# Vector engine's attention pipeline: when the low part of each head's output is cut, and where the attention step sits in the key-value up-projection slab

A Trainium2 kernel in raw Bass, reviewed for correctness before it was run.

## The reference

~~~python
import jax, jax.numpy as jnp
from jax import lax
import numpy as np
D_MODEL = 1024
BATCH = 1
SEQ = 256
DEPTH = 1
D_RNN = 1024
RNN_BLOCKS = 8
RNN_BW = D_RNN // RNN_BLOCKS
CONV_W = 4
LRU_C = 8.0
N_HEADS = 8
HEAD_DIM = 128
D_ATTN = N_HEADS * HEAD_DIM
MOBA_BLOCK = 256
MOBA_TOPK = 3
Q_CHUNK = 32
N_BRANCH = 2
D_FF = 2816
FFN_CONV_W = 3
D_IN = 2 * D_RNN + 3 * D_ATTN + N_BRANCH * D_MODEL
EPS = 1e-6
NEG = -1e30
def rmsnorm(x, g):
    xf = x.astype(jnp.float32)
    y = xf * lax.rsqrt(jnp.mean(xf * xf, axis=-1, keepdims=True) + EPS)
    return (y * g.astype(jnp.float32)).astype(x.dtype)
def causal_dwconv(x, w, b):
    width = w.shape[0]
    s = x.shape[1]
    xp = jnp.pad(x, ((0, 0), (width - 1, 0), (0, 0)))
    y = b
    for k in range(width):
        y = y + xp[:, k:k + s] * w[k]
    return y
def rg_lru(x, w_r, b_r, w_i, b_i, lam):
    bsz, s, _ = x.shape
    xb = x.reshape(bsz, s, RNN_BLOCKS, RNN_BW)
    r = jax.nn.sigmoid(jnp.einsum('bsnc,ncd->bsnd', xb, w_r) + b_r).reshape(bsz, s, D_RNN)
    i = jax.nn.sigmoid(jnp.einsum('bsnc,ncd->bsnd', xb, w_i) + b_i).reshape(bsz, s, D_RNN)
    log_a = (-LRU_C * r.astype(jnp.float32)) * jax.nn.softplus(-lam.astype(jnp.float32))
    a = jnp.exp(log_a)
    mult = jnp.sqrt(-jnp.expm1(2.0 * log_a))
    bx = mult * (i * x).astype(jnp.float32)
    def combine(c1, c2):
        a1, b1 = c1
        a2, b2 = c2
        return a1 * a2, a2 * b1 + b2
    _, h = lax.associative_scan(combine, (a, bx), axis=1)
    return h.astype(x.dtype)
def moba_attention(q, k, v):
    bsz, nh, s, hd = q.shape
    nb = -(-s // MOBA_BLOCK)
    s_pad = nb * MOBA_BLOCK
    pad = ((0, 0), (0, 0), (0, s_pad - s), (0, 0))
    q = jnp.pad(q, pad)
    k = jnp.pad(k, pad)
    v = jnp.pad(v, pad)
    kb = k.reshape(bsz, nh, nb, MOBA_BLOCK, hd)
    vb = v.reshape(bsz, nh, nb, MOBA_BLOCK, hd)
    k_mean = jnp.mean(kb.astype(jnp.float32), axis=3)
    n_sel = min(MOBA_TOPK, nb)
    n_chunks = s_pad // Q_CHUNK
    scale = HEAD_DIM ** -0.5
    qc = q.reshape(bsz, nh, n_chunks, Q_CHUNK, hd).transpose(2, 0, 1, 3, 4)
    gather = jax.vmap(jax.vmap(lambda t, ix: t[ix]))
    def chunk_fn(args):
        ci, qi = args
        q_pos = ci * Q_CHUNK + jnp.arange(Q_CHUNK)
        own = (ci * Q_CHUNK) // MOBA_BLOCK
        gate = jnp.einsum('bhqd,bhnd->bhqn', qi.astype(jnp.float32), k_mean)
        gate = jnp.where(jnp.arange(nb) < own, gate, NEG)
        _, idx = lax.top_k(gate, n_sel)
        slot_ok = jnp.arange(n_sel) < own
        k_sel = gather(kb, idx)
        v_sel = gather(vb, idx)
        k_own = lax.dynamic_slice_in_dim(k, own * MOBA_BLOCK, MOBA_BLOCK, axis=2)
        v_own = lax.dynamic_slice_in_dim(v, own * MOBA_BLOCK, MOBA_BLOCK, axis=2)
        s_sel = jnp.einsum('bhqd,bhqnkd->bhqnk', qi, k_sel).astype(jnp.float32) * scale
        s_sel = jnp.where(slot_ok[:, None], s_sel, NEG).reshape(bsz, nh, Q_CHUNK, n_sel * MOBA_BLOCK)
        s_own = jnp.einsum('bhqd,bhkd->bhqk', qi, k_own).astype(jnp.float32) * scale
        k_pos = own * MOBA_BLOCK + jnp.arange(MOBA_BLOCK)
        s_own = jnp.where(k_pos[None, :] <= q_pos[:, None], s_own, NEG)
        p = jax.nn.softmax(jnp.concatenate([s_sel, s_own], axis=-1), axis=-1).astype(v.dtype)
        p_sel = p[..., :n_sel * MOBA_BLOCK].reshape(bsz, nh, Q_CHUNK, n_sel, MOBA_BLOCK)
        p_own = p[..., n_sel * MOBA_BLOCK:]
        return (jnp.einsum('bhqnk,bhqnkd->bhqd', p_sel, v_sel)
                + jnp.einsum('bhqk,bhkd->bhqd', p_own, v_own))
    o = lax.map(chunk_fn, (jnp.arange(n_chunks), qc))
    o = o.transpose(1, 2, 0, 3, 4).reshape(bsz, nh, s_pad, hd)[:, :, :s]
    return o
def first_inputs(seed: int = 0) -> dict:
    key = jax.random.key(seed)
    ks = jax.random.split(key, 24)
    f32 = jnp.float32
    L = DEPTH
    def nrm(k, shape, scale):
        return jax.random.normal(k, shape, f32) * scale
    a0 = jax.random.uniform(ks[9], (L, D_RNN), f32, 0.9, 0.999)
    s0 = a0 ** (1.0 / LRU_C)
    lru_lambda = jnp.log(s0) - jnp.log1p(-s0)
    return {
        "x": jax.random.normal(ks[0], (BATCH, SEQ, D_MODEL), f32),
        "norm1_g": 1.0 + nrm(ks[1], (L, D_MODEL), 0.02),
        "w_in": nrm(ks[2], (L, D_MODEL, D_IN), D_MODEL ** -0.5),
        "conv_w": nrm(ks[3], (L, CONV_W, D_RNN), CONV_W ** -0.5),
        "conv_b": nrm(ks[4], (L, D_RNN), 0.01),
        "w_r": nrm(ks[5], (L, RNN_BLOCKS, RNN_BW, RNN_BW), RNN_BW ** -0.5),
        "b_r": nrm(ks[6], (L, RNN_BLOCKS, RNN_BW), 0.01),
        "w_i": nrm(ks[7], (L, RNN_BLOCKS, RNN_BW, RNN_BW), RNN_BW ** -0.5),
        "b_i": nrm(ks[8], (L, RNN_BLOCKS, RNN_BW), 0.01),
        "lru_lambda": lru_lambda,
        "q_norm_g": 1.0 + nrm(ks[10], (L, HEAD_DIM), 0.02),
        "k_norm_g": 1.0 + nrm(ks[11], (L, HEAD_DIM), 0.02),
        "w_proj_rnn": nrm(ks[12], (L, D_RNN, D_MODEL), D_RNN ** -0.5),
        "w_proj_attn": nrm(ks[13], (L, D_ATTN, D_MODEL), D_ATTN ** -0.5),
        "w_out": nrm(ks[14], (L, D_MODEL, D_MODEL), D_MODEL ** -0.5),
        "norm2_g": 1.0 + nrm(ks[15], (L, D_MODEL), 0.02),
        "w_up": nrm(ks[16], (L, D_MODEL, D_FF), D_MODEL ** -0.5),
        "w_gate": nrm(ks[17], (L, D_MODEL, D_FF), D_MODEL ** -0.5),
        "ffn_conv_w": nrm(ks[18], (L, FFN_CONV_W, D_FF), FFN_CONV_W ** -0.5),
        "ffn_conv_b": nrm(ks[19], (L, D_FF), 0.01),
        "w_down": nrm(ks[20], (L, D_FF, D_MODEL), D_FF ** -0.5),
    }
def first_block(x, norm1_g, w_in, conv_w, conv_b, w_r, b_r, w_i, b_i, lru_lambda,
              q_norm_g, k_norm_g, w_proj_rnn, w_proj_attn, w_out, norm2_g,
              w_up, w_gate, ffn_conv_w, ffn_conv_b, w_down):
    bsz, s, _ = x.shape
    cuts = np.cumsum([D_RNN, D_RNN, D_ATTN, D_ATTN, D_ATTN])
    for l in range(DEPTH):
        h = rmsnorm(x, norm1_g[l])
        u = jnp.einsum('bsd,de->bse', h, w_in[l])
        x_rnn, g_rnn, q, k, v, g_br = jnp.split(u, list(cuts), axis=-1)
        xa = causal_dwconv(x_rnn, conv_w[l], conv_b[l])
        ya = rg_lru(xa, w_r[l], b_r[l], w_i[l], b_i[l], lru_lambda[l]) * jax.nn.gelu(g_rnn)
        q = rmsnorm(q.reshape(bsz, s, N_HEADS, HEAD_DIM), q_norm_g[l]).transpose(0, 2, 1, 3)
        k = rmsnorm(k.reshape(bsz, s, N_HEADS, HEAD_DIM), k_norm_g[l]).transpose(0, 2, 1, 3)
        v = v.reshape(bsz, s, N_HEADS, HEAD_DIM).transpose(0, 2, 1, 3)
        yb = moba_attention(q, k, v).transpose(0, 2, 1, 3).reshape(bsz, s, D_ATTN)
        gates = jax.nn.sigmoid(g_br).reshape(bsz, s, N_BRANCH, D_MODEL)
        merged = (gates[:, :, 0] * jnp.einsum('bsc,cd->bsd', ya, w_proj_rnn[l])
                  + gates[:, :, 1] * jnp.einsum('bsc,cd->bsd', yb, w_proj_attn[l]))
        x = x + jnp.einsum('bsd,de->bse', merged, w_out[l])
        h = rmsnorm(x, norm2_g[l])
        up = causal_dwconv(jnp.einsum('bsd,df->bsf', h, w_up[l]), ffn_conv_w[l], ffn_conv_b[l])
        act = jax.nn.gelu(up) * jnp.einsum('bsd,df->bsf', h, w_gate[l])
        x = x + jnp.einsum('bsf,fd->bsd', act, w_down[l])
    return x
ROPE_THETA = 10000.0
BLOCK = 128
HEAD_DIM_2 = 64
SWA_HEADS = 8
SWA_KV_HEADS = 2
SWA_GROUP = SWA_HEADS // SWA_KV_HEADS
WINDOW = 128
MLA_HEADS = 8
MLA_NOPE_DIM = 64
MLA_ROPE_DIM = 32
MLA_V_DIM = 64
MLA_QK_DIM = MLA_NOPE_DIM + MLA_ROPE_DIM
Q_LORA_RANK = 384
KV_LORA_RANK = 256
D_FF_2 = -(-8 * D_MODEL // (3 * 256)) * 256
IN_SIZES = [
    SWA_HEADS * HEAD_DIM_2,
    SWA_KV_HEADS * HEAD_DIM_2,
    SWA_KV_HEADS * HEAD_DIM_2,
    Q_LORA_RANK,
    KV_LORA_RANK,
    MLA_ROPE_DIM,
    D_MODEL,
    D_MODEL,
]
IN_WIDTH = int(sum(IN_SIZES))
IN_OFFSETS = [int(v) for v in np.cumsum(IN_SIZES)[:-1]]
def rmsnorm_2(x, g):
    xf = x.astype(jnp.float32)
    xf = xf * lax.rsqrt(jnp.mean(xf * xf, axis=-1, keepdims=True) + EPS)
    return (xf * g.astype(jnp.float32)).astype(x.dtype)
def rope_tables(seq, dim):
    inv = ROPE_THETA ** (-jnp.arange(0, dim, 2, dtype=jnp.float32) / dim)
    ang = jnp.arange(seq, dtype=jnp.float32)[:, None] * inv[None, :]
    return jnp.cos(ang)[:, None, :], jnp.sin(ang)[:, None, :]
def apply_rope(x, cos, sin):
    xf = x.astype(jnp.float32)
    x1, x2 = jnp.split(xf, 2, axis=-1)
    out = jnp.concatenate([x1 * cos - x2 * sin, x2 * cos + x1 * sin], axis=-1)
    return out.astype(x.dtype)
def swa_sink_attention(q, k, v, sinks):
    B, S = q.shape[0], q.shape[1]
    nb = S // BLOCK
    qb = q.reshape(B, nb, BLOCK, SWA_KV_HEADS, SWA_GROUP, HEAD_DIM_2)
    def band(t):
        tp = jnp.pad(t, ((0, 0), (BLOCK, 0), (0, 0), (0, 0)))
        tb = tp.reshape(B, nb + 1, BLOCK, SWA_KV_HEADS, HEAD_DIM_2)
        return jnp.concatenate([tb[:, :-1], tb[:, 1:]], axis=2)
    kw, vw = band(k), band(v)
    s = jnp.einsum('bnqhgd,bnkhd->bnhgqk', qb, kw,
                   preferred_element_type=jnp.float32) * (HEAD_DIM_2 ** -0.5)
    qi = jnp.arange(BLOCK)[:, None]
    kj = jnp.arange(2 * BLOCK)[None, :]
    diff = qi - kj + BLOCK
    band_ok = (diff >= 0) & (diff < WINDOW)
    kpos = jnp.arange(nb)[:, None] * BLOCK + kj - BLOCK
    mask = band_ok[None] & (kpos >= 0)[:, None, :]
    s = jnp.where(mask[None, :, None, None], s, -jnp.inf)
    sink = sinks.astype(jnp.float32).reshape(1, 1, SWA_KV_HEADS, SWA_GROUP, 1, 1)
    m = jnp.maximum(jnp.max(s, axis=-1, keepdims=True), sink)
    p = jnp.exp(s - m)
    denom = jnp.sum(p, axis=-1, keepdims=True) + jnp.exp(sink - m)
    p = (p / denom).astype(v.dtype)
    o = jnp.einsum('bnhgqk,bnkhd->bnqhgd', p, vw)
    return o.reshape(B, S, SWA_HEADS * HEAD_DIM_2)
def mla_attention(q_nope, q_rope, k_nope, k_rope, v):
    B, S = q_nope.shape[0], q_nope.shape[1]
    nb = S // BLOCK
    scale = MLA_QK_DIM ** -0.5
    kpos = jnp.arange(S)
    def to_blocks(t):
        return jnp.moveaxis(t.reshape(B, nb, BLOCK, *t.shape[2:]), 1, 0)
    def one_block(args):
        qn, qr, n = args
        s = (jnp.einsum('bqhd,bkhd->bhqk', qn, k_nope, preferred_element_type=jnp.float32)
             + jnp.einsum('bqhr,bkr->bhqk', qr, k_rope, preferred_element_type=jnp.float32)) * scale
        qpos = n * BLOCK + jnp.arange(BLOCK)
        causal = kpos[None, :] <= qpos[:, None]
        s = jnp.where(causal[None, None], s, -jnp.inf)
        p = jax.nn.softmax(s, axis=-1).astype(v.dtype)
        return jnp.einsum('bhqk,bkhd->bqhd', p, v)
    o = lax.map(one_block, (to_blocks(q_nope), to_blocks(q_rope), jnp.arange(nb)))
    return jnp.moveaxis(o, 0, 1).reshape(B, S, MLA_HEADS * MLA_V_DIM)
def second_inputs(seed: int = 0) -> dict:
    key = jax.random.key(seed)
    ks = jax.random.split(key, 17)
    f32 = jnp.float32
    def w(k, shape, fan_in):
        return jax.random.normal(k, shape, f32) * (fan_in ** -0.5)
    def gain(k, shape):
        return 1.0 + 0.02 * jax.random.normal(k, shape, f32)
    L = DEPTH
    return {
        "x": jax.random.normal(ks[0], (BATCH, SEQ, D_MODEL), f32),
        "mix_norm_g": gain(ks[1], (L, D_MODEL)),
        "w_in": w(ks[2], (L, D_MODEL, IN_WIDTH), D_MODEL),
        "swa_sinks": 0.5 * jax.random.normal(ks[3], (L, SWA_HEADS), f32),
        "q_norm_g": gain(ks[4], (L, Q_LORA_RANK)),
        "w_uq": w(ks[5], (L, Q_LORA_RANK, MLA_HEADS * MLA_QK_DIM), Q_LORA_RANK),
        "kv_norm_g": gain(ks[6], (L, KV_LORA_RANK)),
        "w_ukv": w(ks[7], (L, KV_LORA_RANK, MLA_HEADS * (MLA_NOPE_DIM + MLA_V_DIM)), KV_LORA_RANK),
        "w_o_swa": w(ks[8], (L, SWA_HEADS * HEAD_DIM_2, D_MODEL), SWA_HEADS * HEAD_DIM_2),
        "w_o_mla": w(ks[9], (L, MLA_HEADS * MLA_V_DIM, D_MODEL), MLA_HEADS * MLA_V_DIM),
        "w_out": w(ks[10], (L, D_MODEL, D_MODEL), D_MODEL),
        "ffn_norm_g": gain(ks[11], (L, D_MODEL)),
        "w_gate": w(ks[12], (L, D_MODEL, D_FF_2), D_MODEL),
        "w_up": w(ks[13], (L, D_MODEL, D_FF_2), D_MODEL),
        "w_down": w(ks[14], (L, D_FF_2, D_MODEL), D_FF_2),
        "final_norm_g": gain(ks[15], (D_MODEL,)),
    }
def second_block(x, mix_norm_g, w_in, swa_sinks, q_norm_g, w_uq, kv_norm_g, w_ukv,
              w_o_swa, w_o_mla, w_out, ffn_norm_g, w_gate, w_up, w_down, final_norm_g):
    B, S = x.shape[0], x.shape[1]
    cos_a, sin_a = rope_tables(S, HEAD_DIM_2)
    cos_b, sin_b = rope_tables(S, MLA_ROPE_DIM)
    for l in range(DEPTH):
        h = rmsnorm_2(x, mix_norm_g[l])
        proj = h @ w_in[l]
        qa, ka, va, q_lat, kv_lat, k_r, g_a, g_b = jnp.split(proj, IN_OFFSETS, axis=-1)
        qa = apply_rope(qa.reshape(B, S, SWA_HEADS, HEAD_DIM_2), cos_a, sin_a)
        ka = apply_rope(ka.reshape(B, S, SWA_KV_HEADS, HEAD_DIM_2), cos_a, sin_a)
        va = va.reshape(B, S, SWA_KV_HEADS, HEAD_DIM_2)
        o_a = swa_sink_attention(qa, ka, va, swa_sinks[l])
        cq = rmsnorm_2(q_lat, q_norm_g[l])
        qb = (cq @ w_uq[l]).reshape(B, S, MLA_HEADS, MLA_QK_DIM)
        q_nope, q_rope = jnp.split(qb, [MLA_NOPE_DIM], axis=-1)
        q_rope = apply_rope(q_rope, cos_b, sin_b)
        ckv = rmsnorm_2(kv_lat, kv_norm_g[l])
        kvb = (ckv @ w_ukv[l]).reshape(B, S, MLA_HEADS, MLA_NOPE_DIM + MLA_V_DIM)
        k_nope, vb = jnp.split(kvb, [MLA_NOPE_DIM], axis=-1)
        k_rope = apply_rope(k_r[:, :, None, :], cos_b, sin_b)[:, :, 0, :]
        o_b = mla_attention(q_nope, q_rope, k_nope, k_rope, vb)
        y = jax.nn.sigmoid(g_a) * (o_a @ w_o_swa[l]) + jax.nn.sigmoid(g_b) * (o_b @ w_o_mla[l])
        x = x + y @ w_out[l]
        h = rmsnorm_2(x, ffn_norm_g[l])
        x = x + (jax.nn.silu(h @ w_gate[l]) * (h @ w_up[l])) @ w_down[l]
    return rmsnorm_2(x, final_norm_g)
def setup_inputs(seed=0):
    out = dict(first_inputs(seed))
    for name, value in second_inputs(seed + 1).items():
        if name != "x":
            out[name + "_2"] = value
    return out
def reference(
    x, norm1_g, w_in, conv_w, conv_b, w_r, b_r, w_i, b_i, lru_lambda, q_norm_g, k_norm_g,
    w_proj_rnn, w_proj_attn, w_out, norm2_g, w_up, w_gate, ffn_conv_w, ffn_conv_b, w_down,
    mix_norm_g_2, w_in_2, swa_sinks_2, q_norm_g_2, w_uq_2, kv_norm_g_2, w_ukv_2, w_o_swa_2,
    w_o_mla_2, w_out_2, ffn_norm_g_2, w_gate_2, w_up_2, w_down_2, final_norm_g_2,
):
    x = first_block(
        x, norm1_g, w_in, conv_w, conv_b, w_r, b_r, w_i, b_i, lru_lambda, q_norm_g, k_norm_g,
        w_proj_rnn, w_proj_attn, w_out, norm2_g, w_up, w_gate, ffn_conv_w, ffn_conv_b, w_down,
    )
    return second_block(
        x, mix_norm_g_2, w_in_2, swa_sinks_2, q_norm_g_2, w_uq_2, kv_norm_g_2, w_ukv_2,
        w_o_swa_2, w_o_mla_2, w_out_2, ffn_norm_g_2, w_gate_2, w_up_2, w_down_2, final_norm_g_2,
    )
_drawn_inputs = setup_inputs
def setup_inputs(seed=0):
    import zlib
    import numpy as np
    out = dict(_drawn_inputs(seed))
    spreads = {}
    factors = {'norm1_g': 6.286,
     'conv_b': 3.466,
     'b_r': 8.0,
     'b_i': 8.0,
     'q_norm_g': 8.0,
     'k_norm_g': 8.0,
     'norm2_g': 3.353,
     'ffn_conv_b': 8.0,
     'mix_norm_g_2': 8.0,
     'swa_sinks_2': 165.083,
     'q_norm_g_2': 8.0,
     'kv_norm_g_2': 8.0,
     'ffn_norm_g_2': 13.455,
     'final_norm_g_2': 23.969}
    for name, (base, spread) in spreads.items():
        noise = np.random.default_rng([zlib.crc32(name.encode()), seed]).standard_normal(out[name].shape)
        drawn = base * np.exp(spread * noise) if base else spread * noise
        out[name] = __import__('jax').numpy.asarray(drawn.astype(out[name].dtype))
    for name, factor in factors.items():
        out[name] = (out[name] * factor).astype(out[name].dtype)
    return out
~~~

## The kernel before

This version passed the check below.

Parts that the change does not touch are left out, as marked.

~~~python
import numpy as np
import concourse.bass as bass
from concourse import mybir
from contextlib import ExitStack
P = 128
SEQ = 256
HALVES = SEQ // P
D = 1024
KD = D // P
FF = 2816
FT = FF // P
HEADS = 8
SLAB = 2048
WIDE = SLAB // KD
RING = 3
EPS = 1e-6
NEG = -1e30
KW = 4
FKW = 3
D_IN2 = 3488
SEQ_COLS = 1440
QLAT, KVLAT = 384, 256
OFF_KA, OFF_VA, OFF_QL, OFF_KVL, OFF_KR = 512, 640, 768, 1152, 1408
MLA_D, NOPE, ROPE, VD = 96, 64, 32, 64
PARAMS = ("norm1_g", "conv_w", "conv_b", "b_r", "b_i", "lru_lambda", "norm2_g", "mix_norm_g_2", "ffn_norm_g_2",
          "q_norm_g_2", "kv_norm_g_2", "q_norm_g", "k_norm_g", "ffn_conv_w", "ffn_conv_b")
PCOLS = (KD, KW * KD, KD, KD, KD, KD, KD, KD, KD, QLAT // P, KVLAT // P, 1, 1, FKW * FT, FT)
# ... lines 28 to 48 left out
SLABS = len(PLAN)
STEPS = FF // WIDE
S_XR, S_G, S_RI, S_Q, S_K, S_V, S_GATE, S_PR, S_PA, S_OUT = 0, 4, 8, 9, 13, 17, 21, 29, 33, 37
S_RNN = S_Q + 1
# ... lines 53 to 81 left out
GROUPS = group_plan()
GROUP_OF = {(s, i): g for g, (s, i, _) in enumerate(GROUPS)}
# ... lines 84 to 98 left out
BANK, BEFORE = bank_plan()
# ... lines 100 to 102 left out
LAG_S, LAG_E, LAG_N, LAG_PT, LAG_PV = 1, 2, 3, 4, 5
# ... lines 104 to 110 left out
STEPS_AT = [0, 2, 2, 1, 1, 1, 1, 2, 2, 2, 2, 2, 2, 1]
# ... lines 112 to 115 left out
def gate_of(s):
# ... lines 117 to 120 left out
    return None
def unit_of(step):
    if 0 <= step < HEADS:
        return step
# ... lines 125 to 127 left out
def program(nc, t):
    f32, f32r = mybir.dt.float32, mybir.dt.float32r
    ALU, ACT, AX = mybir.AluOpType, mybir.ActivationFunctionType, mybir.AxisListType.X
    with ExitStack() as ctx:
        def sb(name, shape, dt=f32):
            return ctx.enter_context(nc.sbuf_tensor(name, shape, dt))
        def sem(name):
            return ctx.enter_context(nc.semaphore(name))
# ... lines 136 to 141 left out
        X = sb("x_res", [P, KD, SEQ])
        XA = sb("xa", [P, SLAB])
        GG = sb("gg", [P, SLAB])
        VV = sb("vv", [P, SLAB])
        T0 = sb("gate0", [P, KD, SEQ])
        T1 = sb("gate1", [P, KD, SEQ])
        QK = sb("qk", [P, 2 * SLAB])
# ... lines 149 to 186 left out
        SQ = VV[:, :].rearrange("p (k n) -> p k n", k=KD)
# ... lines 188 to 216 left out
        pp = [ctx.enter_context(nc.psum_tensor(f"pp{i}", [P, 2, 512], f32)) for i in range(4)]
        ps = [pp[i // 2][:, i % 2, :] for i in range(8)]
        UP, GATE = pp[3], pp[0]
        def strip_banks(strip):
            return (ps[6], ps[7]) if strip % 2 == 0 else (ps[4], ps[5])
        PST, PSS, PSPT, PSPV, PSA, PSB = ps[2], (ps[3], ps[7]), (ps[4], ps[6]), ps[5], ps[6], ps[7]
# ... lines 223 to 258 left out
        POOL_MERGES = 2
        CQ_ROUND = ((0, 1), (2, 3), (4,))
# ... lines 261 to 370 left out
        def _(e):
# ... lines 372 to 392 left out
            def roots(n, seq):
# ... lines 394 to 396 left out
                e.activation(root[:, :], sums_banks(n)[0][:, 0:SEQ], ACT.Sqrt, bias=epst[:, :], scale=1.0 / D).then_inc(rms_root, 1)
            def att(step):
                kind_base = 0 if step < 100 else 100
                u = unit_of(step)
# ... lines 401 to 420 left out
                if u is not None:
                    e.wait_ge(aPV, u + 1)
                    rows, chunk = yb_place(u)
                    e.activation(pairs[2][0][rows, chunk, :], PSPV[rows, 0:SEQ], ACT.Copy).then_inc(aH, 1)
                u = unit_of(step - LAG_E) if step - LAG_E >= kind_base else None
                if u is not None:
                    e.wait_ge(aM, u + 1)
                    if u >= 3:
# ... lines 429 to 447 left out
            e.wait_ge(in_par, 16)
            norm_hi(0, pcol[:, G1:G1 + KD], pairs[0][0], range(KD))
            for i in range(4):
                squares(0, i)
# ... lines 452 to 455 left out
            def xa_parts(s):
                e.wait_ge(xa_ready, s + 1)
                e.activation(pairs[1][0][:, 2 * s:2 * s + 2, :], xa[:, 2 * s:2 * s + 2, :], ACT.Copy).then_inc(xa_hi, 1)
            for s in range(S_XR, S_G):
                if s == S_XR:
# ... lines 461 to 539 left out
            def merge_parts(first, n0):
                def run(i):
                    e.wait_ge(merged, n0 + i + 1)
                    e.activation(pairs[0][0][:, 2 * i:2 * i + 2, :], T0[:, 2 * i:2 * i + 2, :],
                                 ACT.Copy).then_inc(m_hi, 1)
                return run
            e.wait_ge(ya_lo, KD)
            mp = merge_parts(S_PA, 0)
            for s in range(S_GATE, FFN1):
                for step in steps_at(s):
                    att(step)
                if early_att(s):
                    pre(s + 2)
                last = s in (S_OUT - 1, FFN1 - 1)
                if not last and not early_att(s + 1):
                    pre(s + 3)
                if S_PA <= s < S_OUT:
                    mp(s - S_PA)
                if s >= S_OUT:
                    i = s - S_OUT
                    norm_hi(1, pcol[:, G2:G2 + KD], pairs[2][0], (2 * i, 2 * i + 1))
                    squares(1, i)
                if last:
# ... lines 563 to 567 left out
            def ffn(which, base, n0, func):
# ... lines 569 to 573 left out
                def post(j, pre_a, pre_b, pre_c, last=False):
                    cross(j, 0, upn[:, :, FKW - 1:] if which == 1 else cv, UP)
                    pre_a()
                    cross(j, 1, gt, GATE)
                    if not last:
                        pre_b()
                    if which == 1:
# ... lines 581 to 584 left out
                    e.activation(buf, buf, func).then_inc(f_glu, 1)
                    if not last:
                        pre_c()
                    e.wait_ge(f_act, j + (n0 + 1))
                    if not last and not (isinstance(j, int) and j == 0):
                        e.wait_ge(down_used, j + n0 // STEPS * (STEPS - 1))
                    e.activation(act_parts[last][0], actf, ACT.Copy).then_inc(f_hi, 1)
# ... lines 592 to 603 left out
            ffn(1, FFN1, 0, ACT.Gelu_apprx_tanh)
            norm_hi(2, pcol[:, MIXG:MIXG + KD], pairs[0][0], range(KD))
            for i in range(4):
                squares(2, i)
# ... lines 608 to 624 left out
            def cq_parts(r):
                e.wait_ge(cq_T, r + 1)
                for c in CQ_ROUND[r]:
                    e.activation(pairs[1][0][:, c, :], (PSA, PSPT[0], PSA)[r][:, SEQ * (c % 2):SEQ * (c % 2) + SEQ],
                                 ACT.Copy, scale=pcol[:, QLG + c:QLG + c + 1]).then_inc(cq_hi, 1)
            for s in range(S2_GA, FFN2):
                steps = steps_at(s)
                for step in steps[:1]:
                    att(step)
                if early_att(s) and not late_cut(s):
                    pre(s + 2)
                for step in steps[1:]:
                    att(step)
                if s == S2_GA + 1:
                    cq_parts(0)
# ... lines 640 to 663 left out
                if s >= S2_OUT:
                    i = s - S2_OUT
                    norm_hi(3, pcol[:, FFNG:FFNG + KD], pairs[2][0], (2 * i, 2 * i + 1))
                    squares(3, i)
                if last:
                    pre(s + 3)
                if gate_of(s - 1) is not None:
                    i = gate_of(s - 1)
                    e.wait_ge(bank_free["dve"], emptied(GROUP_OF[(s - 1, 0)])[1])
# ... lines 673 to 676 left out
                for c in range(2):
                    ins = e.activation(VV[:, 0:512], ps[2 + 2 * h + c][:, :], ACT.Square,
                                       accum_out=fin[:, 2 * h + c:2 * h + c + 1])
                    link(ins)
                link(e.activation(fin2[:, h:h + 1], fin[:, 2 * h:2 * h + 1], ACT.Identity,
                                  bias=fin[:, 2 * h + 1:2 * h + 2]))
                e.activation(fin2[:, 2 + h:3 + h], fin2[:, h:h + 1], ACT.Sqrt, bias=epst[:, :],
                             scale=1.0 / D).then_inc(fin_root, 1)
        @block.vector
        def _(e):
            count = [0]
            def link(ins):
                count[0] += 1
                ins.then_inc(dve_step, 1)
                e.wait_ge(dve_step, count[0])
            def lo(s, slot):
                e.wait_ge(hi_ready, s + 1)
                e.tensor_tensor(wlo[slot][:, :], raw[slot][:, :], whi[slot][:, :].bitcast(f32),
                                ALU.subtract).then_inc(lo_ready, 1)
            def pre(s):
                if s < SLABS:
                    lo(s, s % RING)
            def bc2(ap, n):
                return ap.unsqueeze(1).to_broadcast([P, n, SEQ])
            def norm_lo(n, gains, lo_dst, hi_src, chunks):
                for c in chunks:
                    e.wait_ge(*x_value(n, c))
                    e.wait_ge(h_hi, KD * n + c + 1)
                    e.scalar_tensor_tensor(lo_dst[:, c, :], X[:, c, :], gains[:, c:c + 1],
                                           hi_src[:, c, :].bitcast(f32), ALU.mult, ALU.subtract).then_inc(h_lo, 1)
            def inv(n, seq):
                if seq:
                    e.wait_ge(rms_root2, n // 2 + 1)
                    e.reciprocal(rstd_sq[:, :], root2[:, :]).then_inc(rstd2_ready, 1)
                e.wait_ge(rms_root, n + 1)
                e.reciprocal(rstd_bc[:, :], root[:, :]).then_inc(rstd_ready, 1)
                e.wait_ge(rstd_ready, n + 1)
            def normed(g, dst):
                e.wait_ge(group_done, g + 1)
                e.tensor_tensor(dst, ps[BANK[g]][:, :].rearrange("p (m n) -> p m n", m=2), bc2(rstd_bc[:, :], 2),
                                ALU.mult).then_inc(bank_free["dve"], 1)
            def att(step):
                kind_base = 0 if step < 100 else 100
                u, un, ul = (unit_of(step - lag) if step - lag >= kind_base else None
                             for lag in (LAG_S, LAG_N, LAG_PV))
                if un is not None:
                    e.wait_ge(aE, un + 1)
                    if 8 <= un < 16:
                        link(e.tensor_tensor(sums[:, un % 3, :], sums[:, un % 3, :], esink[:, un % 3, :], ALU.add))
                    link(e.reciprocal(rinv[:, un % 2, :], sums[:, un % 3, :]))
                    e.tensor_scalar(pr[:, un % 3, 0:P], pr[:, un % 3, 0:P], rinv[:, un % 2, 0:1], None, ALU.mult)
                    e.tensor_scalar(pr[:, un % 3, P:3 * P], pr[:, un % 3, P:3 * P], rinv[:, un % 2, 1:2], None,
                                    ALU.mult).then_inc(aN, 1)
                if u is not None:
                    e.wait_ge(aS, u + 1)
                    if u >= 2:
                        e.wait_ge(aE, u - 1)
                    link(e.tensor_tensor(sm[:, u % 2, :], PSS[u % 2][:, 0:3 * P],
                                         masks[:, 1 if 8 <= u < 16 else 0, :], ALU.add))
                    e.reduce_max(mx[:, u % 2, 0:1], sm[:, u % 2, 0:P], AX)
                    link(e.reduce_max(mx[:, u % 2, 1:2], sm[:, u % 2, P:3 * P], AX))
                    if u < 8:
                        e.tensor_tensor(nb[:, u % 3, :], mx[:, u % 2, :], cq[:, 1, :, u], ALU.mult).then_inc(aM, 1)
                    elif u < 16:
                        hd = swa_head(u)
                        e.tensor_scalar(nb[:, u % 3, :], mx[:, u % 2, :], -(64 ** -0.5), sinks[:, 1, hd:hd + 1],
                                        ALU.mult, ALU.min).then_inc(aM, 1)
                    else:
                        e.tensor_scalar(nb[:, u % 3, :], mx[:, u % 2, :], -(MLA_D ** -0.5), None,
                                        ALU.mult).then_inc(aM, 1)
                if ul is not None:
                    e.wait_ge(aH, ul + 1)
                    rows, chunk = yb_place(ul)
                    e.tensor_tensor(pairs[2][1][rows, chunk, :], PSPV[rows, 0:SEQ],
                                    pairs[2][0][rows, chunk, :].bitcast(f32), ALU.subtract).then_inc(aL, 1)
            e.memset(epst[:, :], EPS)
            for b in range(2):
                e.memset(xrp[:, b, :, 0:KW - 1], 0.0)
            e.memset(ones[:, :], 1.0).then_inc(consts, 1)
            e.wait_ge(in_par, 16)
            for half, cut, done in ((0, first_hi, first_lo), (1, hi_ready, lo_ready)):
                cols = slice(SLAB // 2 * half, SLAB // 2 * (half + 1))
                e.wait_ge(cut, 1)
                e.tensor_tensor(wlo[0][:, cols], raw[0][:, cols], whi[0][:, cols].bitcast(f32),
                                ALU.subtract).then_inc(done, 1)
                norm_lo(0, pcol[:, G1:G1 + KD], pairs[0][1], pairs[0][0], range(4 * half, 4 * half + 4))
            e.tensor_scalar(halfb[:, :], pcol[:, BR:BR + 16], 0.5, None, ALU.mult)
            e.tensor_tensor(qkg[:, :], pcol[:, QG:QG + 1], pcol[:, KG:KG + 1], ALU.mult)
            link(e.tensor_scalar(sp[:, 2, :], pcol[:, LAM:LAM + KD], -1.0, None, ALU.mult))
            link(e.tensor_tensor(sp[:, 0, :], sp[:, 2, :], pcol[:, LAM:LAM + KD], ALU.max))
            e.tensor_scalar(sp[:, 3, :], sp[:, 2, :], 0.0, None, ALU.max).then_inc(sp_in, 1)
            pre(1)
            pre(2)
            inv(0, True)
            def taps(s):
                e.wait_ge(tap0, s + 1)
                for k in range(1, KW):
                    for m in range(2):
                        c = 2 * s + m
                        w = CONVW + KD * k + c
                        if k > 1:
                            e.wait_ge(dve_step, count[0] - 1)
                        ins = e.scalar_tensor_tensor(xa[:, c, :], xrp[:, s % 2, m, k:k + SEQ], pcol[:, w:w + 1],
                                                     xa[:, c, :], ALU.mult, ALU.add)
                        if (k, m) != (KW - 1, 1):
                            count[0] += 1
                            ins.then_inc(dve_step, 1)
                ins.then_inc(xa_ready, 1)
            for s in range(S_XR, S_G):
                if s >= 2:
                    e.wait_ge(xa_ready, s - 1)
                normed(GROUP_OF[(s, 0)], xrp[:, s % 2, :, KW - 1:])
                if s:
                    taps(s - 1)
                pre(s + 3)
            for s in range(S_G, S_RI):
                i = s - S_G
                normed(GROUP_OF[(s, 0)], gg[:, 2 * i:2 * i + 2, :])
                if i == 0:
                    taps(S_G - 1)
# ... lines 797 to 827 left out
            for s in range(S_Q, S_GATE):
                if s != S_V:
                    pre(s + 3)
                    if 0 <= s - S_RNN < KD:
                        rnn_chunk(s - S_RNN)
                if s <= S_V and s > S_Q and (s - S_Q) % 2 == 0:
                    strip = strip_of(s - 1)
                    e.wait_ge(head_sq, strip + 1)
# ... lines 836 to 840 left out
                if s == S_V + 1:
                    e.wait_ge(sink_T, 1)
                    link(e.tensor_copy(sinks[:, 0, :], PST[:, 8:8 + HEADS]))
                    e.tensor_scalar(sinks[:, 1, :], sinks[:, 0, :], -1.0, None, ALU.mult).then_inc(sink_ready, 1)
                    e.wait_ge(qk_ss, 1)
# ... lines 846 to 848 left out
                    for h in range(HALVES):
                        kk = k_s[:, h, :].rearrange("p (n d) -> p n d", n=HEADS)
                        ins = e.tensor_tensor(kk, kk, ssqk[:, 1, h, :].unsqueeze(2).to_broadcast([P, HEADS, P]),
                                              ALU.mult)
                    ins.then_inc(qk_scaled, 1)
# ... lines 854 to 865 left out
            def merge(i, n0, cut):
# ... lines 867 to 869 left out
                if i >= POOL_MERGES:
                    e.wait_ge(m_hi, n0 + i + 1)
                    e.tensor_tensor(pairs[0][1][:, tiles, :], T0[:, tiles, :], pairs[0][0][:, tiles, :].bitcast(f32),
                                    ALU.subtract).then_inc(m_lo, 1)
            def residual(s, i):
                g = GROUP_OF[(s, 0)]
# ... lines 876 to 878 left out
            for s in range(S_GATE, FFN1):
                for step in steps_at(s):
                    att(step)
                if early_att(s):
                    pre(s + 2)
# ... lines 884 to 896 left out
                if S_OUT <= s < FFN1:
                    i = s - S_OUT
                    residual(s, i)
                    cut()
                    norm_lo(1, pcol[:, G2:G2 + KD], pairs[2][1], pairs[2][0], (2 * i, 2 * i + 1))
                if s < S_PA:
                    cut()
                if last:
                    pre(s + 3)
            def ffn(which, base, n0, n):
# ... lines 907 to 911 left out
                LINKS = 6 if which == 1 else 1
# ... lines 913 to 920 left out
                def post(j, pre_a, pre_b, pre_c, last=False):
# ... lines 922 to 925 left out
                    llink(j, e.tensor_tensor(dst, dst, bc2(rstd_bc[:, :], 2), ALU.mult))
                    if not last:
                        pre_a()
                    if which == 1:
# ... lines 930 to 950 left out
                    e.tensor_tensor(actf, cv, gt, ALU.mult).then_inc(f_act, 1)
                    if not last:
                        pre_c()
                    e.wait_ge(f_hi, j + (n0 + 1))
                    e.tensor_tensor(act_parts[last][1], actf, act_parts[last][0].bitcast(f32), ALU.subtract).then_inc(f_lo, 1)
                    if last:
                        pre_b()
# ... lines 958 to 968 left out
            for b in range(4):
# ... lines 970 to 972 left out
                if b:
                    norm_lo(2, pcol[:, MIXG:MIXG + KD], pairs[0][1], pairs[0][0], (2 * b - 2, 2 * b - 1))
            norm_lo(2, pcol[:, MIXG:MIXG + KD], pairs[0][1], pairs[0][0], (6, 7))
            pre(S2_SEQ + 1)
            pre(S2_SEQ + 2)
            def rope_queries(a):
                if a == 0:
                    e.wait_ge(in_misc, 16 * 7)
                    e.wait_ge(bank_free["act"], U2_FREE[1])
                src = u2[:, :, 256 * a:256 * a + 256].rearrange("p h (n d) -> p h n d", n=4)
                dst = q_r[:, :, :].rearrange("p h (n b d) -> p h b n d", b=2, d=64)[:, :, a]
                x1, x2 = src[:, :, :, 0:32], src[:, :, :, 32:64]
                cos, sin = (ropeA[:, c, :, :].unsqueeze(2).to_broadcast([P, HALVES, 4, 32]) for c in range(2))
                t0, t1, t2, t3 = (rope_t[:, i, :].rearrange("p (h n d) -> p h n d", h=HALVES, n=4) for i in range(4))
                if a:
                    e.wait_ge(rope_q, a)
                e.tensor_tensor(t0, x1, cos, ALU.mult)
                e.tensor_tensor(t1, x2, sin, ALU.mult)
                e.tensor_tensor(t2, x2, cos, ALU.mult)
                link(e.tensor_tensor(t3, x1, sin, ALU.mult))
                e.tensor_tensor(dst[:, :, :, 0:32], t0, t1, ALU.subtract)
                e.tensor_tensor(dst[:, :, :, 32:64], t2, t3, ALU.add).then_inc(rope_q, 1)
            for s in range(S2_SEQ, S2_GA):
                pre(s + 3)
                if s == S2_SEQ + 1:
                    inv(2, True)
                if S2_SEQ + 2 <= s < S2_SEQ + 4:
                    rope_queries(s - S2_SEQ - 2)
            e.wait_ge(cq_ss, 1)
            e.reciprocal(ss2[:, :, :], r2[:, :, :]).then_inc(cq_r, 1)
            e.wait_ge(cq_r, 1)
            for h in range(HALVES):
                for i, off, width in ((0, OFF_QL, QLAT), (1, OFF_KVL, KVLAT)):
                    ins = e.tensor_scalar(u2[:, h, off:off + width], u2[:, h, off:off + width], ss2[:, i, h:h + 1],
                                          None, ALU.mult)
            ins.then_inc(cq_s, 1)
            def cq_parts(r):
                e.wait_ge(cq_hi, (2, 4, 5)[r])
                for c in CQ_ROUND[r]:
                    e.scalar_tensor_tensor(pairs[1][1][:, c, :],
                                           (PSA, PSPT[0], PSA)[r][:, SEQ * (c % 2):SEQ * (c % 2) + SEQ],
                                           pcol[:, QLG + c:QLG + c + 1],
                                           pairs[1][0][:, c, :].bitcast(f32), ALU.mult,
                                           ALU.subtract).then_inc(cq_lo, 1)
            def kv_evac(i):
                g = GROUP_OF[(S2_UKV, i)]
                e.wait_ge(group_done, g + 1)
                for dst, src in kv_parts(ps[BANK[g]], i // 2, 0):
                    ins = e.tensor_copy(dst, src)
                ins.then_inc(bank_free["dve"], 1)
            for s in range(S2_GA, FFN2):
                steps = steps_at(s)
                if s == S2_UKV:
                    kv_evac(0)
                for step in steps[:1]:
                    att(step)
                if early_att(s) and not late_cut(s) and s < S2_OUT - 1:
                    pre(s + 2)
                for step in steps[1:]:
                    att(step)
                if S2_OSWA <= s < S2_OMLA:
                    e.wait_ge(gate_t, 12)
                    c = 4 * (s - S2_OSWA)
                    branch(GROUP_OF[(s, 0)], slice(c, c + 2), T0)
                if s == S2_GA + 1:
                    cq_parts(0)
                    cq_parts(1)
                if s == S2_GA + 2:
                    cq_parts(2)
                if gate_of(s) is not None:
                    gate(s, gate_of(s))
                if s == S2_UKV:
                    kv_evac(2)
                if S2_UQ <= s <= S2_UKV:
                    pre(s + 2)
                if S2_OSWA <= s < S2_OMLA:
                    c = 4 * (s - S2_OSWA) + 2
                    branch(GROUP_OF[(s, 1)], slice(c, c + 2), T0)
                if S2_OMLA <= s < S2_OUT:
                    e.wait_ge(gate_t, 16)
                    for i in range(2):
                        c = 2 * (s - S2_OMLA) + i
                        branch(GROUP_OF[(s, i)], slice(2 * c, 2 * c + 2), T1)
                        merge(c, 4, (lambda: pre(s + 2)) if s == S2_OUT - 1 and i == 0 else nothing)
                if S2_OUT <= s < FFN2:
                    i = s - S2_OUT
                    residual(s, i)
                    if s < FFN2 - 1:
                        pre(s + 3)
                    norm_lo(3, pcol[:, FFNG:FFNG + KD], pairs[2][1], pairs[2][0], (2 * i, 2 * i + 1))
                if s in (S2_OUT - 1, FFN2 - 1):
                    pre(s + 3)
            ffn(2, FFN2, STEPS, 3)
            e.wait_ge(in_fing, 16)
            for h in range(HALVES):
                e.wait_ge(fin_root, h + 1)
                link(e.reciprocal(finr[:, h:h + 1], fin2[:, 2 + h:3 + h]))
                for c in range(2):
                    cols = slice(512 * c, 512 * c + 512)
                    e.scalar_tensor_tensor(outp[:, h, cols], ps[2 + 2 * h + c][:, :], finr[:, h:h + 1],
                                           fing[:, cols], ALU.mult, ALU.mult).then_inc(y_ready, 1)
        @block.gpsimd
        def _(e):
# ... lines 1076 to 1084 left out
            for s in range(S_XR, S_G):
                e.wait_ge(xa_hi, s + 1)
                e.tensor_tensor(pairs[1][1][:, 2 * s:2 * s + 2, :], xa[:, 2 * s:2 * s + 2, :],
                                pairs[1][0][:, 2 * s:2 * s + 2, :].bitcast(f32), ALU.subtract).then_inc(xa_lo, 1)
            e.wait_ge(group_done, GROUP_OF[(S_RI, 7)] + 1)
            for m in range(KD):
                ya = rnn_t[:, 2 + m % 2, :]
                e.wait_ge(ya_ready, m + 1)
                e.tensor_copy(pairs[1][0][:, m, :], ya).then_inc(ya_hi, 1)
                e.wait_ge(ya_hi, m + 1)
                e.tensor_tensor(pairs[1][1][:, m, :], ya, pairs[1][0][:, m, :].bitcast(f32),
                                ALU.subtract).then_inc(ya_lo, 1)
            def merge_parts(n0):
                for i in range(POOL_MERGES):
                    tiles = slice(2 * i, 2 * i + 2)
                    e.wait_ge(m_hi, n0 + i + 1)
                    e.tensor_tensor(pairs[0][1][:, tiles, :], T0[:, tiles, :], pairs[0][0][:, tiles, :].bitcast(f32),
                                    ALU.subtract).then_inc(m_lo_pool, 1)
            merge_parts(0)
            fold(1)
            fold(2)
            steps = [0]
            def link(ins):
                steps[0] += 1
                ins.then_inc(pool_step, 1)
                e.wait_ge(pool_step, steps[0])
            def rotate(src1, src2, dst1, dst2, cos, sin, n, w, done=None):
                def t3(i):
# ... lines 1113 to 1118 left out
                link(e.tensor_tensor(t3(3), src1, s_, ALU.mult))
                link(e.tensor_tensor(dst1, t3(0), t3(1), ALU.subtract))
                ins = e.tensor_tensor(dst2, t3(2), t3(3), ALU.add)
                if done:
# ... lines 1123 to 1134 left out
            for h in range(HALVES):
# ... lines 1136 to 1139 left out
                ins = e.tensor_copy(kf[:, h, :, NOPE:MLA_D],
                                    krr[:, h, :].unsqueeze(1).to_broadcast([P, HEADS, ROPE]))
            ins.then_inc(rope_k, 1)
            for i in range(2):
                for h in range(HALVES):
                    e.wait_ge(bank_free["act"], emptied(GROUP_OF[(S2_UQ + i, h)])[1])
                    src = qb[:, h, 4 * i:4 * i + 4]
                    rotate(src[:, :, 64:80], src[:, :, 80:96], src[:, :, 64:80], src[:, :, 80:96],
                           ropeB[:, 0, h, :], ropeB[:, 1, h, :], 4, 16, mla_ready if i and h else None)
            merge_parts(4)
            fold(3)
        @block.tensor
        def _(e):
# ... lines 1153 to 1156 left out
            def bank_ready(g):
                s, i = GROUPS[g][:2]
                if s in (S2_GA, S2_GA + 1):
                    e.wait_ge(bank_free["dve"], emptied(GROUP_OF[(FFN1, 2 * STEPS - 1)])[1])
                elif BANK[g] < 2 and g >= 2:
                    who, n = emptied(BEFORE[g])
                    e.wait_ge(bank_free[who], n)
                elif s == S_RI and i >= 4:
                    e.wait_ge(bank_free["act"], emptied(GROUP_OF[(S_RI, i - 4)])[1])
                elif s == S2_OSWA + 1:
# ... lines 1167 to 1173 left out
            def feature_tiles(out, slot, kk, width, act, tiles, k0=0, ready=always):
                for k in range(kk):
                    ready(k)
                    for n, (c, o) in enumerate(tiles):
                        ins = three(out[:, o:o + SEQ], weights(slot, k, slice(c, c + P), width),
                                    (act[0][:, k0 + k, :], act[1][:, k0 + k, :]), n == 0 and k == 0, k == kk - 1)
                return ins
            def feature_pairs(out, slot, ready):
# ... lines 1182 to 1190 left out
            def positions(out, slot, kk, width, act, cols, halves_, k0=0, ready=always):
                for k in range(kk):
                    ready(k)
                    for n, (h, o) in enumerate(halves_):
                        ins = three(out[:, o:o + cols.stop - cols.start],
                                    tuple(a[:, k0 + k, P * h:P * h + P] for a in act),
                                    weights(slot, k, cols, width), n == 0 and k == 0, k == kk - 1)
                return ins
            def strips(s, act, ready):
                strip, half = strip_of(s), PLAN[s][2][1]
                width = strip_width(s)
                if half == 0 and strip >= 2:
                    e.wait_ge(bank_free["act"], emptied(GROUP_OF[(s - 3, 0)])[1])
                for k in range(4):
                    ready(4 * half + k)
                    for h, out in enumerate(strip_banks(strip)):
                        ins = three(out[:, 0:width], tuple(a[:, 4 * half + k, P * h:P * h + P] for a in act),
                                    weights(s % RING, k, slice(0, width), width), k == 0 and half == 0,
                                    k == 3 and half == 1)
                ins.then_inc(group_done, 1)
            def sums(n, seq):
# ... lines 1212 to 1217 left out
                e.matmul(sums_banks(n)[0][:, 0:SEQ], ones[:, :], SQ[:, 0, :], start=True, stop=True).then_inc(ssum, 1)
            def att(step):
                kind_base = 0 if step < 100 else 100
                u = unit_of(step)
                if u is not None and not (8 <= u < 16 and u % 2):
                    n_t = t_count(u)
                    if n_t >= 2:
# ... lines 1225 to 1249 left out
                    ins.then_inc(aT, 1)
                u = unit_of(step - LAG_S) if step - LAG_S >= kind_base else None
                if u is not None:
                    e.wait_ge(aTe, t_count(u))
                    if u >= 2:
                        e.wait_ge(aM, u - 1)
                    b = tbuf(u)
                    rows = slice(0, P) if u < 8 else slice(64 * (u % 2), 64 * (u % 2) + 64) if u < 16 \
                        else slice(0, MLA_D)
                    if u == 1:
                        e.wait_ge(bank_free["act"], emptied(GROUP_OF[(S_GATE - 3, 0)])[1])
                    e.matmul(PSS[u % 2][:, 0:P], qT[rows, b, 0:P], kT[rows, b, 0:P], start=True, stop=True)
                    e.matmul(PSS[u % 2][:, P:3 * P], qT[rows, b, P:SEQ], kT[rows, b, :], start=True,
                             stop=True).then_inc(aS, 1)
                u = unit_of(step - LAG_PT) if step - LAG_PT >= kind_base else None
                if u is not None:
                    e.wait_ge(aN, u + 1)
                    if u >= 2:
# ... lines 1268 to 1272 left out
                    ins.then_inc(aPT, 1)
                u = unit_of(step - LAG_PV) if step - LAG_PV >= kind_base else None
                if u is not None:
                    e.wait_ge(aPTe, u + 1)
                    if u >= 1:
                        e.wait_ge(aL, u)
                    if u < 8:
                        v = [v_s[:, h, P * u:P * u + P] for h in range(2)]
                    elif u < 16:
                        v = [u2[:, h, OFF_VA:OFF_VA + P] for h in range(2)]
                    else:
                        c = (u - 16) // 2
                        v = [vb[:, h, P * c:P * c + P] for h in range(2)]
                    e.matmul(PSPV[:, 0:SEQ], v[0], pT[:, u % 2, 0:SEQ], start=True, stop=False,
                             skip_group_check=True)
                    e.matmul(PSPV[:, P:SEQ], v[1], pT[:, u % 2, SEQ:3 * P], start=False, stop=True,
                             skip_group_check=True).then_inc(aPV, 1)
            def merge_ready(block, k):
# ... lines 1291 to 1295 left out
            def slab(s, act, layout="feature", ready=always, hook=None):
# ... lines 1297 to 1302 left out
                if kind == "strip":
                    strips(s, act, lambda k: (hook() if hook and k % 4 == 2 else None, ready(k)))
                    return
                n = sum(1 for x in GROUPS if x[0] == s)
                for i in range(n):
                    g = GROUP_OF[(s, i)]
                    bank_ready(g)
                    out = ps[BANK[g]]
                    steps = steps_at(s)
                    def at(k, steps=steps, i=i):
                        places = [(0, 2), (0, 5)] if s == S2_GB else [(0, 0), (0, 4) if n == 1 else (1, 0)]
                        for place, step in zip(places, steps):
                            if place == (i, k):
                                att(step)
                        if hook and (i, k) == (0, 4):
                            hook()
                        if s == 0 and k == KD // 2:
                            e.wait_ge(lo_ready, 1)
                        ready(k)
# ... lines 1322 to 1340 left out
            for s in range(S_XR, FFN1):
                if s == S_RI:
                    e.wait_ge(xa_lo, 4)
                if s == S_V:
                    e.wait_ge(in_misc, 16 * 7)
                    e.wait_ge(rstd_ready, 1)
                    e.wait_ge(bank_free["act"], emptied(GROUP_OF[(S_RI, 7)])[1])
                    e.matmul(PST[:, 8:8 + HEADS], ones[0:1, :], rowt[:, :], start=True, stop=True).then_inc(sink_T, 1)
                ready = {
                    S_XR: lambda k: e.wait_ge(h_lo, k + 1),
                    S_PR: lambda k: e.wait_ge(ya_lo, k + 1),
                    S_PA: lambda k: e.wait_ge(aL, k + 1),
                    S_OUT: lambda k: merge_ready(0, k),
                }.get(s, always)
# ... lines 1355 to 1427 left out
            for s in range(S2_SEQ, FFN2):
                ready = {
                    S2_SEQ: lambda k: e.wait_ge(h_lo, 2 * KD + k + 1),
                    S2_UQ: lambda k: e.wait_ge(cq_lo, k + 1),
                    S2_UKV: lambda k: e.wait_ge(cq_lo, 3 + k + 1),
                    S2_OSWA: lambda k: e.wait_ge(aL, 8 + 2 * k + 2),
                    S2_OMLA: lambda k: e.wait_ge(aL, 16 + 2 * k + 2),
                    S2_OUT: lambda k: merge_ready(1, k),
                }.get(s, always)
# ... lines 1437 to 1449 left out
def swa_head(u):
    return (u - 8) // 2 + 4 * ((u - 8) % 2)
def yb_place(u):
    if u < 8:
        return slice(0, P), u
    b = u % 2
    return slice(64 * b, 64 * b + 64), (u - 8) // 2
_INS = ['w_in', 'w_r', 'w_i', 'w_proj_rnn', 'w_proj_attn', 'w_out', 'w_up', 'w_gate', 'w_down', 'w_in_2',
# ... lines 1458 to 1473 left out
def kernel(**inputs):
# ... lines 1475 to 1482 left out
    for name, a in given.items():
        arrays[f"in_{name}"] = a
        t[name] = nc.dram_tensor(f"in_{name}", a.shape, mybir.dt.from_np(a.dtype), kind="ExternalInput").ap()
    t["final_norm_g"] = t["final_norm_g_2"]
    t["out"] = nc.dram_tensor("out", (1, SEQ, D), mybir.dt.float32, kind="ExternalOutput").ap()
# ... lines 1488 to 1491 left out
~~~

## The change

The vector engine's subtraction that forms the low part of an attention unit's output used to close the same step in which the tensor engine produced that output, so the vector engine waited there on the scalar engine's copy. The change moves it to the start of the following step, when that copy should already be finished. The last unit of each block has no following step, so it is still handled at the end of its own step. In the second block the attention step now runs ahead of the first key-value evacuation, to suit the new order.

~~~diff
--- before.py
+++ after.py
@@ -718,8 +718,11 @@
             def att(step):
                 kind_base = 0 if step < 100 else 100
                 u, un, ul = (unit_of(step - lag) if step - lag >= kind_base else None
                              for lag in (LAG_S, LAG_N, LAG_PV))
+                before = unit_of(step - LAG_PV - 1) if step - LAG_PV - 1 >= kind_base else None
+                if before is not None:
+                    out_lo(before)
                 if un is not None:
                     e.wait_ge(aE, un + 1)
                     if 8 <= un < 16:
                         link(e.tensor_tensor(sums[:, un % 3, :], sums[:, un % 3, :], esink[:, un % 3, :], ALU.add))
@@ -743,13 +746,15 @@
                                         ALU.mult, ALU.min).then_inc(aM, 1)
                     else:
                         e.tensor_scalar(nb[:, u % 3, :], mx[:, u % 2, :], -(MLA_D ** -0.5), None,
                                         ALU.mult).then_inc(aM, 1)
-                if ul is not None:
-                    e.wait_ge(aH, ul + 1)
-                    rows, chunk = yb_place(ul)
-                    e.tensor_tensor(pairs[2][1][rows, chunk, :], PSPV[rows, 0:SEQ],
-                                    pairs[2][0][rows, chunk, :].bitcast(f32), ALU.subtract).then_inc(aL, 1)
+                if ul is not None and ul in (7, 8 + 2 * HEADS - 1):
+                    out_lo(ul)
+            def out_lo(u):
+                e.wait_ge(aH, u + 1)
+                rows, chunk = yb_place(u)
+                e.tensor_tensor(pairs[2][1][rows, chunk, :], PSPV[rows, 0:SEQ],
+                                pairs[2][0][rows, chunk, :].bitcast(f32), ALU.subtract).then_inc(aL, 1)
             e.memset(epst[:, :], EPS)
             for b in range(2):
                 e.memset(xrp[:, b, :, 0:KW - 1], 0.0)
             e.memset(ones[:, :], 1.0).then_inc(consts, 1)
@@ -1021,12 +1026,12 @@
                     ins = e.tensor_copy(dst, src)
                 ins.then_inc(bank_free["dve"], 1)
             for s in range(S2_GA, FFN2):
                 steps = steps_at(s)
+                for step in steps[:1]:
+                    att(step)
                 if s == S2_UKV:
                     kv_evac(0)
-                for step in steps[:1]:
-                    att(step)
                 if early_att(s) and not late_cut(s) and s < S2_OUT - 1:
                     pre(s + 2)
                 for step in steps[1:]:
                     att(step)
~~~

## The check

The check is the build for the chip, then a run in the instruction-level simulator with its race detector on. The run must end, and the outputs must be finite and agree with the reference within bounds. The ways it can end:

A. it passes
B. a data race: two accesses to the same memory (SBUF, PSUM or DRAM) that nothing orders, a PSUM bank conflict among them
C. a semaphore race: a wait that different increments can meet, or an increment or clear that is not ordered with a wait and can change what the wait sees
D. deadlock or hang: instructions wait on each other for ever, whether the build finds the cycle, the simulator stops, or the run times out
E. NaN or inf turns up in an output or on the way
F. wrong values: finite, but they differ from the reference by more than the check allows
G. a read of memory that was never written or still holds another tile's data, or an access out of bounds
H. the build refuses the kernel: no space, an operand or instruction that the hardware rules do not allow, or a check of the builder such as low-precision accumulation
I. the chip stops the program with an error

## The review, before the run

**Coverage of units.** The first block needs 8 + 5 = 13 steps, 0..12. `before` is `unit_of(step - 6)`, so steps 6..12 cut units 0..6, and step 12 cuts unit 7 at its end. `STEPS_AT` sums to 21, so the second block has steps 100..120. Steps 106..120 cut units 8..22, and step 120 cuts unit 23, since `8 + 2 * HEADS - 1` is 23. Each unit is cut once and in order, so `aL` reaches 8 and then 24 as before. The `kind_base` guard keeps steps 100..105 from reaching back. `out_lo` is defined before the first call of `att`. Safe.

**PSPV (ps[5]).** The tensor engine writes it, the scalar engine copies it after `aPV`, and the vector engine reads it after `aH`. The next PV waits `e.wait_ge(aL, u)`. That wait covers both readers, because `out_lo` waits `aH` first. The later read stays ordered, with no bank conflict.

**pairs[2][1] readers.** `S_PA` waits `aL >= k + 1`. `S2_OSWA` needs 16 at k = 3, where unit 15 is now cut at step 113. `S2_OMLA` needs 24, which step 120 supplies. All are direct waits on the producer's count.

**New dependency, the main risk.** PV of step t waits for the cut of unit t-6. That cut used to end vector step t-1 and now opens vector step t. Anything the vector engine waits for between those two points must not lie behind PV of step t on the tensor engine, or behind the scalar copy that follows it.

- Slab `S2_UKV`: `kv_evac(0)` waits for group 0. The tensor engine finishes group 0 only after the attention step at place (0,0). With the old order, step 107's PV would wait for `aL >= 10` behind `kv_evac(0)`, a cycle. The diff puts `att` first. Step 107 then needs only `aH >= 10` from scalar step 106, `aE >= 13`, and `aS >= 15`, which the tensor engine issues before its PV. Group 2 waits for `kv_evac(0)`, which now follows. Closed.
- Two-step slabs: only `pre(s + 2)` stands between the steps. It needs the slot of slab s-1, which is already consumed. The scalar engine also does it between the two steps.
- Gate, branch and merge work comes after all of a slab's steps on the vector engine. It waits for groups of that same slab, which precede the next slab's steps on the tensor engine.
- `gate_t` waits of 12 and 16 are met by scalar gate work from earlier slabs, by the slab order the code suggests.
- The first block calls all of a slab's steps first, and its cuts for s+2 or s+3 finish before the next slab's step.

**bank_free["dve"] counts.** `att` never increments this semaphore, so moving it past `kv_evac(0)` keeps the order of increments. `kv_evac(2)` already came after the step, so any consumer needing both halves already waits past it.

**Same-engine hazards.** `out_lo` shares no buffer with the `sm`, `mx`, `nb` or `pr` work around it and does not touch `dve_step`, so the `link` counts are unchanged. The first-block readers of `pairs[2]` finished long before, and a later write can only be safer.

**Numerics and operands.** The subtraction has the same operands, rows and bitcast. No shape or dtype changes, and nothing new is read unwritten.

**Least trust.** The scalar engine's cuts for the late-cut slabs (`S2_UQ` to `S2_UKV`) are not shown. If `pre(s + 2)` sat after the next slab's `att` there, the vector engine's `pre` before `att(106)` would close a cycle. The shared condition `early_att(s) and not late_cut(s)` suggests that it stays in the same slab iteration.

Chances: A 86%, B 3%, C 1%, D 7%, E 0.5%, F 1%, G 0.5%, H 0.5%, I 0.5%.

Forecast: A

## The result

The version passed the check. It also gave the right result on a Trainium2 chip.

## An earlier try

An earlier version of this change deadlocked:

~~~text
DeadlockException: Deadlock detected!
simulate(): machine quiescent with 36 timeline(s) still parked — deadlock:
  core 0 I-1030: parked on SemWait { wait: SyncWait { sync_type: semaphore, id: 161, ant_name: Some("att_PV"), wait_mode: sem_ge_imm, wait_value: Some(11), wait_reg: None }, receive_overhead_ns: 8 }
  core 0 I-1032: parked on DeviceAcquire { device: Engine { engine: Activation, component: WAIT_STAGE }, role: OTHER, parts: DeviceParts { mask: 65535, mode: 0 } }
  core 0 I-2248: parked on SemWait { wait: SyncWait { sync_type: semaphore, id: 112, ant_name: Some("group_done"), wait_mode: sem_ge_imm, wait_value: Some(85), wait_reg: None }, receive_overhead_ns: 7 }
  core 0 I-2249: parked on DeviceAcquire { device: Engine { engine: DVE, component: WAIT_STAGE }, role: OTHER, parts: DeviceParts { mask: 65535, mode: 0 } }
  core 0 I-2251: parked on DeviceAcquire { device: Engine { engine: DVE, component: WAIT_STAGE }, role: OTHER, parts: DeviceParts { mask: 65535, mode: 0 } }
  core 0 I-2253: parked on DeviceAcquire { device: Engine { engine: DVE, component: WAIT_STAGE }, role: OTHER, parts: DeviceParts { mask: 65535, mode: 0 } }
[cut]
~~~

From that version to this one:

~~~diff
--- before.py
+++ after.py
@@ -1021,22 +1021,22 @@
                                            ALU.subtract).then_inc(cq_lo, 1)
             def kv_evac(i):
                 g = GROUP_OF[(S2_UKV, i)]
                 e.wait_ge(group_done, g + 1)
                 for dst, src in kv_parts(ps[BANK[g]], i // 2, 0):
                     ins = e.tensor_copy(dst, src)
                 ins.then_inc(bank_free["dve"], 1)
             for s in range(S2_GA, FFN2):
                 steps = steps_at(s)
+                for step in steps[:1]:
+                    att(step)
                 if s == S2_UKV:
                     kv_evac(0)
-                for step in steps[:1]:
-                    att(step)
                 if early_att(s) and not late_cut(s) and s < S2_OUT - 1:
                     pre(s + 2)
                 for step in steps[1:]:
                     att(step)
                 if S2_OSWA <= s < S2_OMLA:
                     e.wait_ge(gate_t, 12)
                     c = 4 * (s - S2_OSWA)
                     branch(GROUP_OF[(s, 0)], slice(c, c + 2), T0)
                 if s == S2_GA + 1:
~~~

## Which parts matter

Each of these was run through the same check:

- the change without its part at lines 722 to 722 (from `if un is not None:`) of the kernel before: deadlocked ("DeadlockException: Deadlock detected! / simulate(): machine quiescent with 49 timeline(s) still parked — deadlock: /   core 0 I-155: parked on SemWait { wait: SyncWait { sync_type: semaphore, id: 110, ant_name: Some("lo_ready"), wait_mode: sem_ge_imm, wait_value: Some(30), wait_reg: None }, receive_overhead_ns: 0 }")
- the change without its part at lines 1025 to 1028 (from `if s == S2_UKV:`) of the kernel before: deadlocked ("DeadlockException: Deadlock detected! / simulate(): machine quiescent with 36 timeline(s) still parked — deadlock: /   core 0 I-1030: parked on SemWait { wait: SyncWait { sync_type: semaphore, id: 161, ant_name: Some("att_PV"), wait_mode: sem_ge_imm, wait_value: Some(11), wait_reg: None }, receive_overhead_ns: 8 }")

## Why

**The move of the evacuation.** The cycle it removes is fixed by one pair of lines. The tensor engine's PV of unit u waits at `e.wait_ge(aL, u)`, so unit 10 needs `aL` at 10, which is unit 9's cut. Before the change that cut closed the previous `att` call on the vector engine. Now `out_lo(before)` opens the call whose `ul` is 10.

The earlier try kept `kv_evac(0)` ahead of that call, and its output matches. The scalar engine is parked on `att_PV` at 11, which is `e.wait_ge(aPV, u + 1)` for unit 10. The vector engine is parked on `group_done` at 85.

In code order:
- The vector engine stood at `e.wait_ge(group_done, g + 1)` in `kv_evac(0)`, with unit 9's `out_lo` behind it.
- The tensor engine runs the slab's first `att(step)` at place (0, 0), before group 0 of that slab is complete. Its PV of unit 10 therefore stood ahead of the increment that `kv_evac(0)` wanted.

Each waited for the other. The tensor engine's own line is in the cut part of the output, so its place in the cycle is read from the code.

With `att` first, the vector engine cuts unit 9 after `aH` reaches 10, which comes from the scalar engine's previous call. The rest of that call needs `aE` at 13, from the scalar engine's previous call, and scores that the tensor engine issues before its PV. The PV can then run, group 0 finishes, and `kv_evac(0)` follows. The run without this part of the change deadlocked with the same first parked instruction, I-1030.

**The call to `out_lo(before)`.** The run without it deadlocked. By the code, only units 7 and 23 would then be cut, while PV of unit 1 waits for `aL` at 1. The tensor engine stops in step 6. The scalar engine's step 6 then stops at its wait for `aPV` at 2, ahead of its work on unit 4. The vector engine finishes its step 6, and its `pre(s + 2)` after it wants `hi_ready` at 30, which the scalar engine gives only after its own step 6, so the vector engine does not reach step 7. The printed output shows a wait on `lo_ready` at 30, which fits a vector engine that no longer reaches its later cuts. The output does not name that waiter's engine.

**The last unit of each block.** `if ul is not None and ul in (7, 8 + 2 * HEADS - 1)` cuts units 7 and 23 in their own call. Without it `S_PA` would lack `aL` at 8 for its last chunk (not run).

**PSPV.** Three engines use this bank. The scalar engine copies after `aPV`, the vector engine reads after `aH`, and the next PV starts after `aL`. The cut keeps its wait and its increment, so moving it later changes none of that order. A cut without `e.wait_ge(aH, u + 1)` would let both engines read the bank unordered (not run).

**Counts.** `out_lo` does not touch `dve_step`, so `link` still waits for the right values. Each unit is cut once and in order, so the readers' `aL` thresholds keep their meaning.

**Not settled.** The passing run shows that the whole schedule closes. It does not show which left-out waits in the late-cut slabs are close to a cycle. No timings are shown, so whether the move saves time is open.

## On a chip

This version did give the right result on a Trainium2 chip, so nothing is outstanding for the run made. The hazard to watch is two engines in one PSUM bank and quadrant at once, which the Trainium skill's page on PSUM says raises a collision error even when both only read; here the code's `aPV`, `aH` and `aL` waits order the three users of `PSPV`.

## The review in hindsight

The forecast was right. The step that decided it was the rule that "Anything the vector engine waits for between those two points must not lie behind PV of step t on the tensor engine", followed by its use on `S2_UKV`: "step 107's PV would wait for `aL >= 10` behind `kv_evac(0)`, a cycle." The earlier try and the run without that part of the diff both deadlocked there, with the scalar engine parked on `att_PV` at 11, the same unit.

The review also counted that units 0 to 7 and 8 to 23 are each cut once, which covers the `out_lo(before)` call whose removal deadlocked.

The place named for least trust, the scalar engine's cuts in the late-cut slabs, rests on lines that are left out; the passing run settles it. The remark that a later write "can only be safer" holds for what it speaks of, a write after earlier readers of `pairs[2]`. It is no rule about progress: delaying work on an in-order engine is what closed the cycle in the earlier try, and the review's check of the new dependency covered that.

## What to carry to other kernels

When one engine's increment is moved later, list every blocking wait that now stands in front of it on that engine, and check that none needs work which another engine issues after waiting for that increment. Here a move of one step was enough to put an evacuation's wait in between, and the earlier try deadlocked in the simulator. Also count that every trip still makes its increment: the run with the deferred cut left out deadlocked.
